# A change to a kernel

A Trainium2 kernel in raw Bass. Each change is traced through the code before it is run; then its result is given, and at the end why.

## The inputs

From the reference program:

~~~python
D_MODEL = 2048
BATCH = 1
SEQ = 256
DEPTH = 2
N_A = (DEPTH + 1) // 2
N_B = DEPTH - N_A
D_RNN = D_MODEL
LRU_BLOCK = 256
N_BLK = D_RNN // LRU_BLOCK
CONV_W = 4
LRU_C = 8.0
N_HEADS = D_MODEL // 128
NOPE_D = 128
ROPE_D = 64
QK_D = NOPE_D + ROPE_D
V_D = 128
Q_LORA = 512
KV_LORA = 512
ROPE_THETA = 10000.0
Q_BLOCK = 128
D_FF = ((8 * D_MODEL // 3 + 255) // 256) * 256
NORM_EPS = 1e-6
kernel_name = "yoco_rglru_mla_hybrid"
_drawn_inputs = setup_inputs
def setup_inputs(seed: int = 0) -> dict:
    key = jax.random.key(seed)
    ks = jax.random.split(key, 32)
    f32 = jnp.float32
    def w(k, shape, fan_in):
        return jax.random.normal(k, shape, f32) * (fan_in ** -0.5)
    def gain(k, shape):
        return 1.0 + 0.02 * jax.random.normal(k, shape, f32)
    def bias(k, shape):
        return 0.02 * jax.random.normal(k, shape, f32)
    x = jax.random.normal(ks[0], (BATCH, SEQ, D_MODEL), f32)
    offset = jax.random.randint(ks[1], (BATCH, 1), 0, 1024, dtype=jnp.int32)
    positions = offset + jnp.arange(SEQ, dtype=jnp.int32)[None, :]
    u = jax.random.uniform(ks[2], (N_A, D_RNN), f32, minval=0.9, maxval=0.999)
    a0 = u ** (1.0 / LRU_C)
    lru_lambda = jnp.log(a0) - jnp.log1p(-a0)
    return {
        "x": x,
        "positions": positions,
        "norm_mix": gain(ks[3], (DEPTH, D_MODEL)),
        "norm_ffn": gain(ks[4], (DEPTH, D_MODEL)),
        "lru_w_in": w(ks[5], (N_A, D_MODEL, 2 * D_RNN), D_MODEL),
        "lru_b_in": bias(ks[6], (N_A, 2 * D_RNN)),
        "lru_conv_w": w(ks[7], (N_A, CONV_W, D_RNN), CONV_W),
        "lru_conv_b": bias(ks[8], (N_A, D_RNN)),
        "lru_w_gate": w(ks[9], (N_A, N_BLK, LRU_BLOCK, 2 * LRU_BLOCK), LRU_BLOCK),
        "lru_b_gate": bias(ks[10], (N_A, N_BLK, 2 * LRU_BLOCK)),
        "lru_lambda": lru_lambda,
        "lru_w_out": w(ks[11], (N_A, D_RNN, D_MODEL), D_RNN),
        "lru_b_out": bias(ks[12], (N_A, D_MODEL)),
        "kv_norm_in": gain(ks[13], (D_MODEL,)),
        "w_dkv": w(ks[14], (D_MODEL, KV_LORA + ROPE_D), D_MODEL),
        "kv_latent_norm": gain(ks[15], (KV_LORA,)),
        "w_ukv": w(ks[16], (KV_LORA, N_HEADS, NOPE_D + V_D), KV_LORA),
        "k_norm": gain(ks[17], (QK_D,)),
        "w_dq": w(ks[18], (N_B, D_MODEL, Q_LORA), D_MODEL),
        "q_latent_norm": gain(ks[19], (N_B, Q_LORA)),
        "w_uq": w(ks[20], (N_B, Q_LORA, N_HEADS, QK_D), Q_LORA),
        "q_norm": gain(ks[21], (N_B, QK_D)),
        "w_o": w(ks[22], (N_B, N_HEADS * V_D, D_MODEL), N_HEADS * V_D),
        "ffn_w_in": w(ks[23], (DEPTH, D_MODEL, 2 * D_FF), D_MODEL),
        "ffn_w_out": w(ks[24], (DEPTH, D_FF, D_MODEL), D_FF),
    }
def setup_inputs(seed=0):
    import zlib
    import numpy as np
    out = dict(_drawn_inputs(seed))
    spreads = {}
    factors = {'norm_mix': 4.633,
     'norm_ffn': 2.833,
     'lru_b_gate': 8.0,
     'kv_norm_in': 8.0,
     'kv_latent_norm': 8.0,
     'k_norm': 8.0,
     'q_latent_norm': 8.0,
     'q_norm': 8.0,
     'lru_b_out': 2.974}
    for name, (base, spread) in spreads.items():
        noise = np.random.default_rng([zlib.crc32(name.encode()), seed]).standard_normal(out[name].shape)
        drawn = base * np.exp(spread * noise) if base else spread * noise
        out[name] = __import__('jax').numpy.asarray(drawn.astype(out[name].dtype))
    for name, factor in factors.items():
        out[name] = (out[name] * factor).astype(out[name].dtype)
    return out
~~~

## The kernel

This version passes the check below. Parts that the changes do not touch are left out, as marked.

~~~python
from contextlib import ExitStack
import numpy as np
import concourse.bass as bass
from concourse import mybir
F32 = mybir.dt.float32
F32R = mybir.dt.float32r
I32 = mybir.dt.int32
ALU = mybir.AluOpType
ACT = mybir.ActivationFunctionType
AX = mybir.AxisListType
P = 128
SEQ = 256
# ... lines 13 to 71 left out
def build_program(nc, a, out):
    x, positions = a["x"], a["positions"]
    ctx = ExitStack()
    with ctx:
# ... lines 76 to 250 left out
        k_rs = sem("k_rs")
# ... lines 252 to 255 left out
        k_norm = sem("k_norm")
# ... lines 257 to 268 left out
        v_done = sem("v_done")
# ... lines 270 to 273 left out
        def vector_loads():
# ... lines 275 to 281 left out
            yield rows[88:89, 0, :], a["k_norm"][0:NOPE].rearrange("(r c) -> r c", c=P)
# ... lines 283 to 288 left out
        def rope_loads():
            yield posi[:, :], positions[0].rearrange("(t p) -> p t", p=P)
            yield invf[:, :], a["inv_freq"][0:1, :].broadcast_to([P, 32])
            yield rope_g[:, 0, :], a["k_norm"][NOPE:QK].rearrange("(o d) -> o d", o=1).broadcast_to([P, ROPE])
# ... lines 293 to 296 left out
        def _(sp_):
            for t in range(NT):
                sp_.dma_start(h[:, t, :], x[0, t * P:(t + 1) * P, :]).then_inc(x_in[t], 16)
            def load(m, s, src, dst=None, in_place=False):
                if not (isinstance(m, int) and m == 0):
# ... lines 302 to 412 left out
        def is_sum(i, u):
            return u in S_UNITS and not (isinstance(i, int) and i in (0, FB))
# ... lines 415 to 433 left out
        def _(act):
            A = nc.scalar
            def split(m, s, of_pair=False):
                if isinstance(m, int) and 4 * m + s >= CHUNKS:
                    return
                size = chunk_size(4 * m + s if isinstance(m, int) else s + (C_PAIR if of_pair else 0))
                act.wait_ge(raw_in[s], 16 * m + 16)
                if not (isinstance(m, int) and m == 0):
# ... lines 442 to 484 left out
            def split_sums(m, s, q, e, tiles=UP_TILES, g_no=None):
                b21, b12 = tiles[1], tiles[2]
                first = slice(0, b21 + 1, b21)
# ... lines 488 to 493 left out
                A.activation(w_hi[s][:, first, :], raw[s][:, first, :], ACT.Copy)
# ... lines 495 to 550 left out
            def up(f, c0, d):
                def silu(t, src):
                    return A.activation(gtmp[:, t, :], src, ACT.Silu, scale=stat(RS + 2 * (d + 1) + t))
                def following(i, u):
                    i, u = i + u // 4, (u + 4) % 8
                    if isinstance(i, int) and i == FB:
# ... lines 557 to 561 left out
                def body(i, odd):
                    result, shared = banks_of(odd)
                    for u in range(8):
                        if u == 0:
                            gT_out(i - 1, i + FB * f, shared[0:2])
                        if u in (3, 4) and isinstance(i, int) and i == FB - 1:
# ... lines 568 to 678 left out
                act.wait_ge(a_done, k0 + 4)
                if k0:
                    act.wait_ge(z_done, k0 // 4)
                A.activation(feat[:, 40:44, :], feat[:, 32 + k0 % 8:36 + k0 % 8, :], ACT.Square)
                for k in range(k0, k0 + 4):
                    A.activation(feat[:, 16 + k, :], feat[:, 16 + k, :], ACT.Tanh,
                                 scale=decay[:, 1, k:k + 1]).then_inc(tanh_done, 1)
            def sqrt_batch(bt):
                act.wait_ge(z_done, 2 * (bt + 1))
                s8 = feat[:, 16 + 8 * bt:24 + 8 * bt, :]
                A.activation(s8, s8, ACT.Sqrt).then_inc(sqrt_done, 1)
            for s in range(16):
                n = C_GEL + s
                if s % 4 == 3:
                    j = s // 4
                    act.wait_ge(chunk_used, n + 1)
                    if j:
                        act.wait_ge(y_done, j)
                    else:
                        act.wait_ge(ix_done, 8)
                    for q in range(4):
                        A.activation(gi[:, q, :], lru_bank(12 + j, q), ACT.Identity,
                                     bias=col(1, B_IN + 4 * j + q)).then_inc(gel_in, 1)
                if s == 12:
                    stationary(0, 0, act_slot(0))
                split((n + 4) // 4, s % 4)
                if s % 4 == 3:
                    for q in range(4):
                        act.wait_ge(halves_done, 4 * (NB + j) + q + 1)
                        A.activation(gi[:, q, :], gi[:, q, :], ACT.Gelu_apprx_tanh).then_inc(act_hi_done, 1)
                if s in (0, 1, 4, 5):
                    decay_tiles({0: 0, 1: 4, 4: 8, 5: 12}[s])
                if s in (2, 6):
                    sqrt_batch(s // 4)
            project(0)
            up(0, C_UP0, 0)
            two_pass(0)
            for j in range(8):
                if j == 0:
                    act_tiles(1, 3)
                    act.wait_ge(hT_copied, 8)
                act.wait_ge(chunk_used, C_DKV + j + 1)
                if j < 7:
                    split((C_DKV + j + 4) // 4, j % 4)
                for k in (2 * j, 2 * j + 1):
                    A.activation(act_hi[:, k, :], feat[:, k, :], ACT.Copy,
                                 scale=col(0, G_MIX1 + k)).then_inc(act_hi_done, 1)
                if j == 7:
                    act.wait_ge(rstd_done, 2)
                    act.wait_ge(act_lo_done, LO0["mix"] + 16)
                    for t in range(NT):
                        for hf in range(2):
                            A.activation(ckr[:, t, hf * HALF:(hf + 1) * HALF], ps[4 + 2 * hf + t][:, 0:HALF], ACT.Copy,
                                         scale=stat(RS + 4 + t)).then_inc(ckr_done, 1)
                    act.wait_ge(ckr_done, 4)
                    act.wait_ge(h_sq, 2 * NB)
                    for t in range(NT):
                        A.activation(junk[:, t, :], ckr[:, t, 0:KV_LORA], ACT.Square, accum_out=stat(SS_C + t))
                        i = A.activation(gtmp[:, t, 0:ROPE], ckr[:, t, KV_LORA:DKV], ACT.Square,
                                         accum_out=stat(SS_KR + t))
                    i.then_inc(c_sq, 1)
                if j == 7:
                    split((C_DKV + j + 4) // 4, j % 4)
            def latent_hi(i, g0):
                act.wait_ge(cT_mm, i + 1)
                for q in range(LT):
                    A.activation(act_hi[:, 4 * i + q, :], latent_psum(i, q), ACT.Copy,
                                 scale=col(0, g0 + q)).then_inc(c_hi, 1)
            for j in range(4):
                if j == 2:
                    latent_hi(0, G_CKV)
                if j == 3:
                    act.wait_ge(chunk_used, C_DQ + 4)
                    act.wait_ge(c_sq, 1)
                    for t in range(NT):
                        if t:
                            act.wait_ge(cq_done, 1)
                        A.activation(junk[:, t, :], ps[2 + t][:, :], ACT.Square, scale=stat(RS + 4 + t),
                                     accum_out=stat(SS_Q + t)).then_inc(cq_sq, 1)
                split((C_DQ + j + 4) // 4, j)
# ... lines 759 to 765 stand in the diff
                if old:
                    for e in range(2):
                        act.wait_ge(s_max, 2 * p - 3 + e)
                        for t in range(NT):
                            sl = prob(e, t)
                            i = A.activation(sl, sl, ACT.Exp, bias=stat(NMX + 2 * e + t), scale=-1.0,
                                             accum_out=stat(PSUMS + 2 * e + t))
                    i.then_inc(s_exp, 1)
                if first:
                    latent_hi(1, G_CQ)
                if live:
                    act.wait_ge(chunk_used, 2 * p + (C_PAIR + 1))
                    if not first:
                        act.wait_ge(q_ss, p)
# ... lines 780 to 785 stand in the diff
                    A.activation(qnT[:, :, :].rearrange("p e s -> p (e s)"), ps[5][:, :], ACT.Copy,
                                 scale=col(0, G_QN)).then_inc(t_act, 1)
                if live:
                    split(m + (C_PAIR // 4 + 1), 2 * u)
# ... lines 790 to 797 stand in the diff
                    for t in range(NT):
                        i = A.activation(sq[:, t, :, :], q_psum(t), ACT.Square)
                    i.then_inc(q_sq, 1)
                if old:
                    act.wait_ge(o_mm, p - 1)
                    A.activation(feat[:, bass.ds(2 * p - 4, 2), :], ps[7][:, :].rearrange("p (e s) -> p e s", e=2),
                                 ACT.Copy).then_inc(o_done, 1)
                if live:
                    if not first:
                        values()
                    if group is not None:
                        stationary(2, group, wo_slot(group))
                    split(m + (C_PAIR // 4 + 1), 2 * u + 1, True)
            pair(0, 0, mid=False, old=False, first=True)
            pair(0, 1, old=False)
            with act.Fori(1, PAIRS // 2 - 1) as m:
                pair(m, 0)
                pair(m, 1)
            pair(PAIRS // 2 - 1, 0, group=0)
            pair(PAIRS // 2 - 1, 1, group=1)
            pair(PAIRS // 2, 0, live=False)
            pair(PAIRS // 2, 1, live=False, mid=False)
            project(2)
            up(1, C_UP1, 2)
            two_pass(1)
        @block.vector
        def _(dve):
            V = nc.vector
            def split(m, s, of_pair=False, to=w_lo):
                if isinstance(m, int) and 4 * m + s >= CHUNKS:
                    return
                size = chunk_size(4 * m + s if isinstance(m, int) else s + (C_PAIR if of_pair else 0))
                dve.wait_ge(w_hi_done, 4 * m + s + 1)
                V.tensor_tensor(flat_chunk(to, s, size), flat_chunk(raw, s, size),
                                flat_chunk(w_hi, s, size).bitcast(F32), ALU.subtract).then_inc(w_lo_done, 1)
            def lo_tile(k, src, g):
                return V.scalar_tensor_tensor(out=act_lo[:, k, :], in0=src, scalar=g,
                                              in1=act_hi[:, k, :].bitcast(F32), op0=ALU.mult, op1=ALU.subtract)
            def act_tiles(kind, b):
                for q in range(4):
                    k = 4 * b + q
                    if kind == "x":
                        dve.wait_ge(act_hi_done, k + 1)
                    elif q % 2 == 0:
                        dve.wait_ge(act_hi_done, HI0[kind] + k + 2)
                        if kind == 1:
                            dve.wait_ge(hT_copied, k // 2 + 1)
                        elif b and q == 0:
                            dve.wait_ge(side_copied, 3 * (kind // 2) + b)
                    lo_tile(k, xT_psum(b, q) if kind == "x" else hT_psum(kind, b, q),
                            col(0, gain[kind] + k)).then_inc(act_lo_done, 1)
            def stationary(g, slot, n):
                dve.wait_ge(st_hi, n)
                V.tensor_tensor(act_lo[:, slot:slot + 4, :], feat[:, 4 * (g % FB):4 * (g % FB) + 4, :],
                                act_hi[:, slot:slot + 4, :].bitcast(F32), ALU.subtract).then_inc(st_lo, 1)
            def sums(m, s, q, e, tiles=UP_TILES):
                b11, b21, b12, b22 = (raw[s][:, n, :] for n in tiles)
                dve.wait_ge(raw_in[s], 16 * m + 16)
                dve.wait_ge(chunk_used, 4 * m + s - 3)
                t13, t4 = sum_tiles(t_raw, e)[:, 0:2, :], sum_tiles(t_raw, e)[:, 2, :]
                V.tensor_tensor(t13[:, 0, :], b11, b12, ALU.add)
                V.tensor_tensor(t13[:, 1, :], b12, b22, ALU.add).then_inc(t_sum, 1)
                dve.wait_ge(t_sum, 3 * q + 1)
                V.tensor_tensor(b12, t13[:, 0, :], b22, ALU.add).then_inc(t_sum, 1)
                dve.wait_ge(t_sum, 3 * q + 2)
                V.tensor_tensor(t4, b12, b21, ALU.add).then_inc(t_sum, 1)
            def split_sums(m, s, q, e):
                dve.wait_ge(sum_hi, 2 * q + 1)
                V.tensor_tensor(sum_tiles(w_lo_t, e)[:, 0:2, :], sum_tiles(t_raw, e)[:, 0:2, :],
                                sum_hi_tiles(e)[:, 0:2, :].bitcast(F32), ALU.subtract)
                dve.wait_ge(sum_hi, 2 * q + 2)
                dve.wait_ge(t_sum, 3 * q + 3)
                V.tensor_tensor(flat_chunk(raw_lo, s, KC * W), flat_chunk(raw, s, KC * W),
                                flat_chunk(w_hi, s, KC * W).bitcast(F32), ALU.subtract)
                dve.wait_ge(w_hi_done, 4 * m + s + 1)
                V.tensor_tensor(sum_tiles(w_lo_t, e)[:, 2, :], sum_tiles(t_raw, e)[:, 2, :],
                                sum_hi_tiles(e)[:, 2, :].bitcast(F32), ALU.subtract).then_inc(w_lo_done, 1)
            def shared_add(shared, n_p1, n_done):
                n = 2 * n_p1
                dve.wait_ge(p1_done, n_p1 + 1)
# ... lines 878 to 984 left out
            def up(f, c0, d):
# ... lines 986 to 988 left out
                def following(i, u):
                    i, u = i + u // 4, (u + 4) % 8
                    m, s = 2 * i + ((c0 + u) // 4), u % 4
                    if isinstance(i, int) and i == FB:
# ... lines 993 to 1011 left out
                def body(i, odd):
                    result, shared = banks_of(odd)
                    for u in range(8):
                        if u in (3, 4) and isinstance(i, int) and i == FB - 1:
                            stationary(u - 3, act_slot(u - 3), DOWN_G0[d + 1] + u - 2)
                        if u == 6:
                            shared_add(shared, i + (SUM_BLOCKS * f - 1), i + (FB + 2) * f)
                            following(i, 5)
                            if isinstance(i, int) and i == FB - 1:
# ... lines 1021 to 1116 left out
            def convolve(j):
                for q in range(4):
                    dve.wait_ge(act_hi_done, HI0["lru"] + 4 * j + q + 1)
                    V.tensor_tensor(utmp[:, q, 3:3 + SEQ], utmp[:, q, 3:3 + SEQ], lru_low(j, q),
                                    ALU.add).then_inc(halves_done, 1)
                for w in (3, 2, 1, 0):
                    for q in range(4):
                        k = 4 * j + q
                        tap = col(1, CONV_W + KT * w + k)
                        src, dst = utmp[:, q, w:w + SEQ], feat[:, k, :]
                        if w == 3:
                            dve.wait_ge(halves_done, k + 1)
                            i = V.tensor_scalar(dst, src, tap, col(1, CONV_B + k), ALU.mult, ALU.add)
                        else:
                            dve.wait_ge(conv_step, 12 * j + 4 * (2 - w) + q + 1)
                            i = V.scalar_tensor_tensor(out=dst, in0=src, scalar=tap, in1=dst,
                                                       op0=ALU.mult, op1=ALU.add)
                        if w:
                            i.then_inc(conv_step, 1)
                i.then_inc(conv_done, 1)
            for n in range(C_REC, C_GATE):
                if n == 2:
                    columns(1, ROWS_B)
                    columns(2, ROWS_C)
                if n == 4:
                    dve.wait_ge(cols_done, 3)
                    step(V.scalar_tensor_tensor(out=sp[:, 0, :], in0=cols[:, 2, LAM:LAM + KT], scalar=-1.0,
                                                in1=cols[:, 2, LAM:LAM + KT], op0=ALU.mult, op1=ALU.max))
                    V.tensor_scalar(sp[:, 2, :], cols[:, 2, LAM:LAM + KT], -1.0, 0.0, ALU.mult,
                                    ALU.max).then_inc(lam_done, 1)
                if n == 5:
                    dve.wait_ge(lam_exp, 1)
                    y, s1, s2, q1 = sp[:, 1, :], sp[:, 3, :], sp[:, 4, :], sp[:, 5, :]
                    step(V.tensor_scalar(s1, y, 2.0, None, ALU.add))
                    step(V.reciprocal(s1, s1))
                    step(V.tensor_tensor(s1, s1, y, ALU.mult))
                    step(V.tensor_tensor(s2, s1, s1, ALU.mult))
                    step(V.tensor_scalar(q1, s2, 1.0 / 15, None, ALU.mult))
                    for c in (13, 11, 9, 7, 5, 3):
                        step(V.scalar_tensor_tensor(out=q1, in0=q1, scalar=1.0 / c, in1=s2, op0=ALU.add, op1=ALU.mult))
                    step(V.scalar_tensor_tensor(out=q1, in0=q1, scalar=1.0, in1=s1, op0=ALU.add, op1=ALU.mult))
                    step(V.scalar_tensor_tensor(out=q1, in0=q1, scalar=2.0, in1=sp[:, 2, :], op0=ALU.mult, op1=ALU.add))
                    V.tensor_scalar(decay[:, 0, :], q1, -8.0, None, ALU.mult)
                    V.tensor_scalar(decay[:, 1, :], q1, 8.0, None, ALU.mult).then_inc(decay_done, 1)
                if n == 4:
                    dve.wait_ge(rope_in, ROPE_ALL)
                    step(V.tensor_copy(posf[:, :], posi[:, :]))
                    for t in range(NT):
                        step(V.tensor_scalar(ang[:, 0, t, :], invf[:, :], posf[:, t:t + 1], None, ALU.mult))
                    reduce_angle(2, 1, 0.0, 0.0)
                    reduce_angle(4, 3, 0.25, float(np.pi / 2))
                    V.tensor_copy(posf[:, :], posi[:, :]).then_inc(angles_done, 1)
                if n % 4 == 3:
                    convolve(n // 4)
                if n in (7, 11):
                    rec_lo_block(n // 4 * 2 - 2)
                    rec_lo_block(n // 4 * 2 - 1)
                split((n + 4) // 4, n % 4)
            for c in range(4):
                for n in (2 * c, 2 * c + 1):
                    if n + 4 < 8:
                        rec_lo_block(n + 4)
                split((C_GATE + c + 4) // 4, c)
            def gain_of_input(hb):
                t4 = feat[:, 16 + 4 * hb:20 + 4 * hb, :]
                dve.wait_ge(tanh_done, 4 * hb + 4)
                V.scalar_tensor_tensor(out=t4, in0=feat[:, 40:44, :], scalar=1.0, in1=t4, op0=ALU.add,
                                       op1=ALU.mult).then_inc(z_step, 1)
                dve.wait_ge(z_step, hb + 1)
                V.tensor_scalar(t4, t4, 1e-34, None, ALU.max).then_inc(z_done, 1)
            def scans(bt):
                dve.wait_ge(sqrt_done, bt + 1)
                dve.wait_ge(ix_done, 4 * (bt + 1))
                s8 = feat[:, 16 + 8 * bt:24 + 8 * bt, :]
                V.tensor_tensor(s8, s8, feat[:, 8 * bt:8 * bt + 8, :], ALU.mult).then_inc(b_done, 1)
                dve.wait_ge(b_done, bt + 1)
                for k in range(8 * bt, 8 * bt + 8):
                    V.tensor_tensor_scan(feat[:, k, :], feat[:, 32 + k % 8, :], feat[:, 16 + k, :], 0.0,
                                         ALU.mult, ALU.add).then_inc(scan_done, 1)
            for s in range(16):
# ... lines 1197 to 1209 stand in the diff
                if s % 4 == 3:
                    dve.wait_ge(act_hi_done, HI0["lru"] + 48 + 4 * (j + 1))
                    dve.wait_ge(scan_done, 4 * (j + 1))
                    y4 = feat[:, 4 * j:4 * j + 4, :]
                    V.tensor_tensor(y4, y4, gi[:, :, :], ALU.mult).then_inc(y_done, 1)
            project(0)
            up(0, C_UP0, 0)
            two_pass(0)
            for j in range(8):
                if j == 0:
                    act_tiles(1, 3)
                if j < 7:
                    split((C_DKV + j + 4) // 4, j % 4)
                for k in (2 * j, 2 * j + 1):
                    dve.wait_ge(act_hi_done, HI0["mix"] + k + 1)
                    lo_tile(k, feat[:, k, :], col(0, G_MIX1 + k)).then_inc(act_lo_done, 1)
            dve.wait_ge(ckr_done, 4)
            dve.wait_ge(rope_done, 1)
            kraw = ckr[:, :, KV_LORA:DKV]
            V.tensor_tensor(rot_k[:, :, 0:32], kraw[:, :, 32:64], rope_s[:, 0, :, 0:32], ALU.mult)
            V.tensor_tensor(rot_k[:, :, 32:64], kraw[:, :, 0:32], rope_s[:, 0, :, 32:64], ALU.mult)
            V.tensor_tensor(kr_all[:, :, :], kraw, rope_c[:, 0, :, :], ALU.mult).then_inc(kr_step, 1)
            dve.wait_ge(kr_step, 1)
            V.tensor_tensor(kr_all[:, :, :], kr_all[:, :, :], rot_k[:, :, :], ALU.add).then_inc(kr_step, 1)
            dve.wait_ge(kr_step, 2)
            def latent_norm(i, buf, rs):
                dve.wait_ge(c_rstd, i + 1)
                for t in range(NT):
                    k = V.tensor_scalar(buf[:, t, 0:KV_LORA], buf[:, t, 0:KV_LORA], stat(rs + t), None, ALU.mult)
                k.then_inc(c_norm, 1)
            def latent_lo(i, g0):
                for q in range(LT):
                    if q % 2 == 0:
                        dve.wait_ge(c_hi, LT * i + q + 2)
                    lo_tile(4 * i + q, latent_psum(i, q), col(0, g0 + q)).then_inc(c_lo, 1)
            latent_norm(0, ckr, RS_C)
            split((C_DKV + 7 + 4) // 4, 3)
            for j in range(4):
                if j == 2:
                    latent_lo(0, G_CKV)
                if j == 3:
                    dve.wait_ge(chunk_used, C_DQ + 4)
                    for t in (1, 0):
                        if t == 0:
                            dve.wait_ge(cq_sq, 1)
                        V.tensor_scalar(cq[:, t, :], ps[2 + t][:, :], stat(RS + 4 + t), None,
                                        ALU.mult).then_inc(cq_done, 1)
                    dve.wait_ge(cq_done, 2)
                    latent_norm(1, cq, RS_Q)
                split((C_DQ + j + 4) // 4, j)
            def pair(m, u, live=True, mid=True, old=True, group=None):
                p = 2 * m + u
                def least():
                    dve.wait_ge(s_mm, p)
                    V.memset(stat(WAIT_SLOT), 0.0)
                    for e in range(2):
                        for t in range(NT):
                            i = V.tensor_tensor_reduce(prob(e, t), score_psum(e, t), mask_of(t), -SCALE, 3e38,
                                                       ALU.add, ALU.min, stat(NMX + 2 * e + t))
                        i.then_inc(s_max, 1)
                if old:
                    dve.wait_ge(s_exp, p - 1)
                    V.reciprocal(stat(RPS, 4), stat(PSUMS, 4)).then_inc(s_step, 1)
                    dve.wait_ge(s_step, p - 1)
                    for e in range(2):
                        for t in range(NT):
                            i = V.tensor_scalar(prob(e, t), prob(e, t), stat(RPS + 2 * e + t), None, ALU.mult)
                    i.then_inc(p_done, 1)
                if mid:
                    dve.wait_ge(t_mm, p)
                    V.tensor_copy(krT[:, :], ps[6][:, 0:SEQ])
                    for e in range(2):
                        rows_e = slice(e * ROPE, (e + 1) * ROPE)
                        i = V.tensor_copy(qrT[rows_e, e, :], ps[6][rows_e, SEQ:2 * SEQ])
                    i.then_inc(t_dve, 1)
                if live and not mid:
                    latent_lo(1, G_CQ)
                if live:
                    dve.wait_ge(k_sq, p + 1)
                    V.tensor_reduce(stat(SS_K, 4), sq[:, :, :, 0:NOPE], AX.X, ALU.add).then_inc(k_ss, 1)
                if old:
                    dve.wait_ge(pt_mm, p - 1)
                    V.tensor_copy(pT[:, 1, :], ps[6][:, 0:3 * P]).then_inc(pt_dve, 1)
                if isinstance(m, int) and p == PAIRS:
                    split(C_WO // 4, 2)
                if mid and (not live or group == 1):
                    split(m + (C_PAIR // 4 + (u + 1) // 2), (2 * u + 3) % 4, True)
                if live:
                    dve.wait_ge(k_rs, p + 1)
                    for t in range(NT):
                        rs = stat(RS_K + 2 * t, 2)[:, :, None]
                        V.tensor_tensor(kn[:, t, :, :], kv_psum(t)[:, :, 0:NOPE], rs.broadcast_to([P, 2, NOPE]),
                                        ALU.mult)
                        i = V.tensor_tensor(kr[:, t, :, :], kr_all[:, t, None, :].broadcast_to([P, 2, ROPE]),
                                            rs.broadcast_to([P, 2, ROPE]), ALU.mult)
                    i.then_inc(k_norm, 1)
                    if mid and group != 1:
                        split(m + (C_PAIR // 4 + (u + 1) // 2), (2 * u + 3) % 4, True)
                    dve.wait_ge(q_sq, p + 1)
                    V.tensor_reduce(stat(SS_QH, 4), sq[:, :, :, :], AX.X, ALU.add).then_inc(q_ss, 1)
                if mid:
                    least()
                if live:
                    dve.wait_ge(q_rs, p + 1)
                    for t in range(NT):
                        rs = stat(RS_QH + 2 * t, 2)[:, :, None]
                        i = V.tensor_tensor(qn[:, t, :, :], q_psum(t), rs.broadcast_to([P, 2, QK]), ALU.mult)
                    i.then_inc(q_step, 1)
                    dve.wait_ge(q_step, 2 * p + 1)
                    sn = rope_s[:, 1, :, None, :].broadcast_to([P, NT, 2, ROPE])
                    cs = rope_c[:, 1, :, None, :].broadcast_to([P, NT, 2, ROPE])
                    V.tensor_tensor(rot[:, :, :, 0:32], qn[:, :, :, NOPE + 32:QK], sn[:, :, :, 0:32], ALU.mult)
                    V.tensor_tensor(rot[:, :, :, 32:64], qn[:, :, :, NOPE:NOPE + 32], sn[:, :, :, 32:64], ALU.mult)
                    V.tensor_tensor(qr[:, :, :, :], qn[:, :, :, NOPE:QK], cs, ALU.mult).then_inc(q_step, 1)
                    dve.wait_ge(q_step, 2 * p + 2)
                    V.tensor_tensor(qr[:, :, :, :].rearrange("p t e d -> p (t e d)"),
                                    qr[:, :, :, :].rearrange("p t e d -> p (t e d)"),
                                    rot[:, :, :, :].rearrange("p t e d -> p (t e d)"), ALU.add).then_inc(q_norm, 1)
                    if group is not None:
                        stationary(group, wo_slot(group), DOWN_G0[2] + group + 1)
                    if group != 1:
                        split(m + (C_PAIR // 4 + 1), 2 * u)
            pair(0, 0, mid=False, old=False)
            pair(0, 1, old=False)
            with dve.Fori(1, PAIRS // 2 - 1) as m:
                pair(m, 0)
                pair(m, 1)
            pair(PAIRS // 2 - 1, 0, group=0)
            pair(PAIRS // 2 - 1, 1, group=1)
            pair(PAIRS // 2, 0, live=False)
            pair(PAIRS // 2, 1, live=False, mid=False)
            project(2)
            up(1, C_UP1, 2)
            two_pass(1)
        @block.gpsimd
        def _(pool):
            G = nc.gpsimd
            n_pool = [0]
            def step(ins):
                n_pool[0] += 1
                ins.then_inc(pool_step, 1)
                pool.wait_ge(pool_step, n_pool[0])
            step(G.memset(ident[:, :], 0.0))
            G.affine_select(out=ident[:, :], in_=ident[:, :], compare_op=ALU.not_equal, fill=1.0, base=0,
                            pattern=[[-1, P]], channel_multiplier=1).then_inc(ident_done, 1)
            G.memset(minus_half[:, :], -0.5)
            G.memset(stat(QK_EPS4, 4), QK * EPS)
            G.memset(stat(INV_QK4, 4), 1.0 / QK)
            G.memset(utmp[:, :, 0:3], 0.0)
            step(G.memset(mask[:, :], 0.0))
            for c in (0, 2):
                tri = mask[:, c * P:(c + 1) * P]
                i = G.affine_select(out=tri, in_=tri, compare_op=ALU.is_ge, fill=NEG, base=0,
                                    pattern=[[-1, P]], channel_multiplier=1)
            i.then_inc(consts, 1)
            def rstd(ss, rs, n, width, signal):
                step(G.tensor_scalar(stat(rs, n), stat(ss, n), 1.0 / width, EPS, ALU.mult, ALU.add))
                G.tensor_tensor(stat(rs, n), stat(rs, n), minus_half[:, 0:n], ALU.pow).then_inc(signal, 1)
            for t in range(NT):
                pool.wait_ge(x_sq[t], 1)
                rstd(SS_X + t, RS + t, 1, D, x_rstd)
            pool.wait_ge(w_lo_done, 2)
            for dst, src in rope_in_loads:
                pool.dma_start(dst, src, allow_slow_non_contiguous=True).then_inc(rope_in, 16)
            pool.wait_ge(sin_done, 1)
            for kind in range(2):
                for t in range(NT):
                    for half in range(2):
                        cut = slice(32 * half, 32 * half + 32)
                        other = slice(32 - 32 * half, 64 - 32 * half)
                        G.tensor_tensor(rope_c[:, kind, t, cut], ang[:, 7, t, :], rope_g[:, kind, cut], ALU.mult)
                        i = G.tensor_tensor(rope_s[:, kind, t, cut], ang[:, 6 - half, t, :], rope_g[:, kind, other],
# ... lines 1382 to 1420 left out
        def _(pe):
            T = nc.tensor
            def products(outs, k, t_of, s, kk, c0, width, first, last):
                for t in range(NT):
                    hi, lo = (buf[:, k, t * P:(t + 1) * P] for buf in (act_hi, act_lo))
                    passes = ((hi, w_hi), (hi, w_lo), (lo, w_hi))
                    for n, (x_part, w_part) in enumerate(passes):
                        wp = t_of(w_part, s, kk)[:, c0:c0 + width]
                        i = T.matmul(outs[t], x_part, wp, start=first and n == 0, stop=last and n == 2)
# ... lines 1430 to 1432 left out
            def chunk(m, s, outs, k0, first, last, width=W, rows_of=chunk_rows, between=None, at=2, low_parts=0):
                pe.wait_ge(w_lo_done, 4 * m + s + 1)
                for kk in range(KC):
# ... lines 1436 to 1439 left out
                    i = products(outs, k0 + kk, rows_of, s, kk, 0, width, first and kk == 0, last and kk == KC - 1)
# ... lines 1441 to 1456 left out
            def product(bank, x, w, first, last):
                for n, (x_part, w_part) in enumerate(((x[0], w[0]), (x[0], w[1]), (x[1], w[0]))):
                    i = T.matmul(bank[:, :], x_part, w_part, start=first and n == 0, stop=last and n == 2)
# ... lines 1460 to 1462 left out
            def plain_unit(s, k0, result, first, last, ks=(0, 1), tiles=UP_TILES, lo=raw_lo, halves=(0, 1)):
                for kk in ks:
                    for t in range(NT):
                        for half in halves:
                            w = tuple(buf[s][:, tiles[2 * half + kk], :] for buf in (w_hi, lo))
                            i = product(result[2 * t + half], x_tile(k0 + kk, t), w, first and kk == 0,
# ... lines 1469 to 1479 left out
            def sum_unit(s, e, j, k0, result, shared, first, last, gT_needed, tiles=UP_TILES):
# ... lines 1481 to 1487 left out
                product(shared[2], s2, t2, first, last)
                product(shared[3], s3, t3, first, last)
                if first:
                    pe.wait_ge(gT_act, gT_needed)
                product(shared[0], x_tile(k0, 0), b11, first, last)
                return product(shared[1], s1, t1, first, last)
# ... lines 1494 to 1609 left out
            def lru_tiles(idx, s, kks, move, first, last):
                for kk in kks:
                    x_hi, x_lo = move(kk)
                    for q in range(4):
                        wh, wl = (buf[s][:, kk, q * P:(q + 1) * P] for buf in (w_hi, w_lo))
                        for n, (w_part, x_part) in enumerate(((wh, x_hi), (wh, x_lo), (wl, x_hi))):
                            i = T.matmul(lru_bank(idx, q), w_part, x_part, start=first and kk == kks[0] and n == 0,
# ... lines 1617 to 1742 left out
            def scores(p):
                pe.wait_ge(t_act, p)
                pe.wait_ge(t_dve, p)
                if isinstance(p, int) and p == 1:
# ... lines 1747 to 1753 left out
            def pair(m, u, mid=True, old=True):
                p = 2 * m + u
                if mid:
                    pe.wait_ge(v_done, p)
                    pe.wait_ge(k_norm, p)
# ... lines 1759 to 1777 left out
            pe.wait_ge(v_done, PAIRS)
# ... lines 1779 to 1791 left out
NAMES = ["x", "positions", "norm_mix", "norm_ffn", "lru_w_in", "lru_b_in", "lru_conv_w", "lru_conv_b", "lru_w_gate",
         "lru_b_gate", "lru_lambda", "lru_w_out", "lru_b_out", "kv_norm_in", "w_dkv", "kv_latent_norm", "w_ukv",
         "k_norm", "w_dq", "q_latent_norm", "w_uq", "q_norm", "w_o", "ffn_w_in", "ffn_w_out"]
# ... lines 1795 to 1808 left out
~~~

## The check

Each version is built for the chip and then run in the instruction-level simulator with its race detector on. The run must end, and the outputs must be finite and agree with the reference within bounds. A version can fail by a data race, a semaphore race, a deadlock, NaN or inf, wrong values, a read of memory that it has not written, or a refusal by the build. The simulator fills memory that was never written with NaN and refuses most reads of bytes that still belong to an earlier tile.

## Change 1, to the kernel above

~~~diff
--- before.py
+++ after.py
@@ -759,7 +759,8 @@
             def pair(m, u, live=True, mid=True, old=True, first=False, group=None):
                 p = 2 * m + u
                 def values():
-                    act.wait_ge(k_norm, p + 1)
+                    if not first:
+                        act.wait_ge(k_norm, p + 1)
                     for t in range(NT):
                         i = A.activation(v_sb[:, u, t, :, :], kv_psum(t)[:, :, NOPE:NOPE + VD], ACT.Copy)
                     i.then_inc(v_done, 1)
@@ -780,6 +781,8 @@
                     for t in range(NT):
                         i = A.activation(sq[:, t, :, 0:NOPE], kv_psum(t)[:, :, 0:NOPE], ACT.Square)
                     i.then_inc(k_sq, 1)
+                if first:
+                    values()
                 if mid:
                     act.wait_ge(t_mm, p)
                     A.activation(knT[:, :, :].rearrange("p e s -> p (e s)"), ps[4][:, :], ACT.Copy, scale=col(0, G_KN))
@@ -790,8 +793,6 @@
                 if old:
                     act.wait_ge(pt_mm, p - 1)
                     A.activation(pT[:, 0, :], ps[7][:, 0:3 * P], ACT.Copy).then_inc(pt_act, 1)
-                if first:
-                    values()
                 if live:
                     act.wait_ge(chunk_used, 2 * p + (C_PAIR + 2))
                     act.wait_ge(k_ss, p + 1)
@@ -1197,13 +1198,13 @@
                 n = C_GEL + s
                 if s in (1, 2, 5, 6):
                     gain_of_input({1: 0, 2: 1, 5: 2, 6: 3}[s])
-                if s in (3, 7):
-                    scans(s // 4)
                 if s % 4 == 3:
                     j = s // 4
                     for q in range(4):
                         dve.wait_ge(gel_in, 4 * j + q + 1)
                         V.tensor_tensor(gi[:, q, :], gi[:, q, :], lru_low(12 + j, q), ALU.add).then_inc(halves_done, 1)
+                if s in (3, 7):
+                    scans(s // 4)
                 if s == 12:
                     stationary(0, act_slot(0), 1)
                 split((n + 4) // 4, s % 4)
~~~

### Trace

1. Hunks in order.
 - ACT `values()`: its wait on `k_norm` is dropped when `first`. It reads `kv_psum(t)[:, :, NOPE:NOPE + VD]`, writes `v_sb[:, u, t]` and increments `v_done`.
 - ACT `pair`: the `first` call of `values()` now follows the increment of `k_sq`, before the `mid` block.
 - ACT `pair`: the old call after the `old` block is removed.
 - DVE gelu loop: `scans(s // 4)` moves below the four `gi` additions for s = 3 and 7. It touches `feat`, `sqrt_done`, `ix_done`, `b_done` and `scan_done`. The additions touch `gel_in`, `halves_done`, `gi` and the PSUM operand `lru_low`.

2. Which call loses its wait? Only `pair(0, 0, mid=False, old=False, first=True)` sets `first`, so p = 0 and u = 0. With `mid` and `old` false, both removed and new positions lie between the k squares and the wait for `C_PAIR + 2`. The position is therefore unchanged in effect; the missing `k_norm >= 1` is the real change. Later pairs still run `act.wait_ge(k_norm, p + 1)`.

3. Are the value operands ready? ACT has passed `act.wait_ge(chunk_used, 2 * p + (C_PAIR + 1))`, here C_PAIR + 1, and has already squared the k columns of the same PSUM tiles. The v columns come with the same kv unit, though the PE lines that write them are left out. `v_sb[:, 0]` gets its first pair here, so no earlier value pair is lost. `v_done` still rises by 1. Before reusing kv banks the PE pair waits for both `v_done` p and `k_norm` p, so the early `v_done` alone does not release them.

4. Who else touches those banks? DVE at p = 0 waits for `k_sq >= 1`, reduces `sq` from SBUF, increments `k_ss`, then waits for `k_rs >= 1`. It next runs `V.tensor_tensor(kn[:, t, :, :], kv_psum(t)[:, :, 0:NOPE], ...)` for t = 0 and 1, and increments `k_norm`. One kv tile holds 2 heads x (128 + 128) fp32 = 512 values = 2048 bytes, over 128 partitions. That is one whole bank, so the k and v columns of one t share bank and quadrants even though the bytes differ.

5. Does any edge put the ACT copies before the DVE reads? ACT increments `k_sq` on the second Square, before the copies. The chain `k_sq` to `k_ss` to `k_rs` starts there and does not include the copies. The copies increment only `v_done`, and DVE has no wait on it in the pair. The ACT code of the pair contains no increment of `k_rs`; its producer is in omitted lines. If that producer runs on another engine after `k_ss`, it brings no knowledge of the copies. ACT's next shared signal is `q_sq`, which DVE waits for only after `kn`.

6. Does any edge put the DVE reads before the copies? That was exactly `k_norm >= 1`. The ACT wait for `k_ss` comes after the copies. So both directions are open. The Trainium skill's PSUM page says that ScalarE and VectorE on one bank and quadrant collide, read against read included, with bad data and an error. Duration alone probably keeps them apart: two 256-element copies against a 512-element reduction plus the `k_rs` computation. That is timing, not order. Elsewhere the code orders such reads explicitly: for `ps[2 + t]`, DVE takes t = 1 first, then waits for `cq_sq`, while ACT waits for `cq_done` before its t = 1.

7. Can the scan move deadlock? At s = 3 DVE now first needs `gel_in` 1..4. ACT at s = 3 needs `chunk_used` C_GEL + 4 and `ix_done >= 8`. The weights for that chunk were split four units earlier. `ix_done` is produced in omitted lines; whether its second half needs scan 0 is not printed. Scan 0 needs `sqrt_done >= 1`, issued by ACT at s = 2. After `gel_in`, ACT needs `halves_done`, which DVE now supplies earlier. No printed cycle exists.

8. At s = 7, ACT needs `y_done >= 1`. DVE supplied it at the end of s = 3, after scan 0. Scan 1 needs `sqrt_done >= 2`, from ACT s = 6, with z_done 4 from DVE s = 6. The final multiplication still waits for `scan_done >= 4 * (j + 1)`, 4 or 8, and follows the scans. `gi` and the scan's `feat` tiles are disjoint, and `halves_done` keeps its order and count. This hunk closes.

9. Weighing: values, counts and progress appear intact. The open item is the unordered pair of accesses in the kv banks at p = 0, ACT v copies against DVE `kn` reads. An order-based check of PSUM banks would report it on every schedule; a check of bytes or of actual overlap alone might let it through. The forecast is a data race of the bank-conflict kind.

Verdict before the run: it fails with a data race (chance of passing: 32 in 100).

### Result

The version failed with a data race.

~~~text
PsumBankConflict: PSUM bank conflict (core 0): DVE READ(bank0) and the earlier Activation READ(bank0) both use PSUM bank 0, partitions 0-31, and nothing orders them: the earlier instruction is Activation instruction #733 and engine DVE is only synchronized with Activation instructions through #732.
Prior Instruction I-2042 : ACT Activation out=[dt.float32@v_sb_set:[[1024, 128], [1, 256]]] in=[dt.float32@bank0_set+128:[[512, 128], [256, 2], [1, 128]], 0, 1, 0] func=ActivationFunctionType.Copy 
Current Instruction I-4864 : DVE TensorTensor wait:S[k_rs]>=1 out=[dt.float32@kn_set:[[512, 128], [1, 256]]] in=[dt.float32@bank0_set:[[512, 128], [256, 2], [1, 128]], dt.float32@stats_set+34:[[80, 128], [1, 2], [0, 128]]] op=AluOpType.mult 
~~~

## Trying a fix

Steps 4 to 6 found this: Activation #733 is the first value copy of `pair(0, 0)`, I-4864 the `kn` read; DVE's knowledge ends at #732. DVE needs an edge from `v_done`; restoring ACT's `k_norm` wait would undo the change. Later pairs keep that wait.

~~~diff
--- before.py
+++ after.py
@@ -1298,4 +1298,6 @@
                 if live:
                     dve.wait_ge(k_rs, p + 1)
+                    if not mid:
+                        dve.wait_ge(v_done, 1)
                     for t in range(NT):
                         rs = stat(RS_K + 2 * t, 2)[:, :, None]
~~~

Only `pair(0, 0)` is live without `mid`, so the wait is built once. `v_done` rises on the second copy, so both kv banks are covered. The copies directly follow the `k_sq` increment that DVE already awaits, so no cycle arises. The second `v_done` increment follows the first on ACT and also needs `k_norm` 2, so the count is safe. A fault hidden later remains possible but unlikely. Chance of passing: 91 in 100.

The patched version passed the check.

The patched version passed: in the simulator the wait orders the value copies before the `kn` reads, which cures the fault. It was not run on a chip. The patch gives up only the overlap of those copies with the `kn` reads in `pair(0, 0)`; the early `values()` and the scan move stay.

## Why change 1 failed

The Trainium skill's PSUM page rules by bank and quadrant, reads against reads included, so disjoint columns do not help. Before the change, `k_norm >= 1` held the copies back until both `kn` reads were done.

On a chip (not run) the skill page gives `PSUM_COLLISION` and wrong read data if the two reads overlap. The intervening reduction and `k_rs` work probably separates them, but nothing guarantees that.

The trace in hindsight. The forecast was right, by the right cause; steps 4 to 6 decided it.

Step 2 is false in "The position is therefore unchanged in effect". `split(m + (C_PAIR // 4 + 1), 2 * u)` runs between the two positions when `live`, so the copies now come before that split. The conflict does not depend on this.

Step 5 is also false in "ACT's next shared signal is `q_sq`". After the copies comes that same ACT `split`, which makes the `w_hi` chunk that the DVE `split` awaits through `w_hi_done` (the ACT line with the increment is not printed). At p = 0 DVE reaches its own `split`, like the wait for `q_sq`, only after `kn`, so the conclusion stands.

Step 5 left the producer of `k_rs` to omitted lines; the message settles that the wait brings DVE no knowledge of the copies. Step 7 rested partly on the unseen producer of `ix_done`. The patched version keeps the scan move and passed, so in the simulator the move neither deadlocked nor raced there.

To carry over. When a wait between two engines' accesses to one PSUM bank and quadrant is dropped, check that some signal given at or after the completion of the first access still reaches the other engine before its own access, even for disjoint columns and read against read. An earlier signal from the same engine, here `k_sq`, does not cover the later copies.
